# A change to a kernel

A Trainium2 kernel in Tile. Each change is traced through the code before it is run; then its result is given, and at the end why.

## The inputs

From the reference program:

~~~python
D_MODEL = 1024
BATCH = 1
SEQ = 256
DEPTH = 2
N_EVEN = (DEPTH + 1) // 2
N_ODD = DEPTH // 2
N_Q_HEADS = 8
N_KV_HEADS = 2
HEAD_DIM = 64
Q_GROUP = N_Q_HEADS // N_KV_HEADS
WINDOW = 128
ATTN_BLOCK = 128
ALIBI_MAX = 8.0
CONV_WIDTH_B = D_MODEL // 2
CONV_GROUPS_B = 8
CONV_K_B = 3
Q_DIM = N_Q_HEADS * HEAD_DIM
KV_DIM = N_KV_HEADS * HEAD_DIM
EVEN_IN = Q_DIM + 2 * KV_DIM + 3 * CONV_WIDTH_B
EVEN_MIX = Q_DIM + CONV_WIDTH_B
EVEN_SPLITS = (Q_DIM, Q_DIM + KV_DIM, Q_DIM + 2 * KV_DIM, Q_DIM + 2 * KV_DIM + CONV_WIDTH_B, Q_DIM + 2 * KV_DIM + 2 * CONV_WIDTH_B)
LRU_WIDTH = D_MODEL
LRU_HEADS = 8
LRU_HEAD_DIM = LRU_WIDTH // LRU_HEADS
CONV_K_C = 4
LRU_C = 8.0
D_FF = (D_MODEL * 7) // 2
N_EXPERTS = 8
TOP_K = 2
MOE_BLOCK = 128
NORM_EPS = 1e-6
NEG_INF = -1e30
MIX_WIDTH = D_MODEL
FOX_HEADS = MIX_WIDTH // (4 * HEAD_DIM)
MOBA_HEADS = MIX_WIDTH // (4 * HEAD_DIM)
RWKV_HEADS = MIX_WIDTH // (2 * HEAD_DIM)
FOX_WIDTH = FOX_HEADS * HEAD_DIM
RWKV_DECAY_LORA = 64
def setup_inputs(seed=0):
    out = dict(first_inputs(seed))
    for name, value in second_inputs(seed + 1).items():
        if name != "x":
            out[name + "_2"] = value
    return out
def setup_inputs(seed=0):
    import zlib
    import numpy as np
    out = dict(_drawn_inputs(seed))
    spreads = {}
    factors = {'hy_q_gain': 6.197,
     'hy_k_gain': 3.004,
     'rg_gate_a_b': 6.388,
     'rg_gate_x_b': 8.0,
     'ffn1_norm_2': 4.118,
     'mix_norm_2': 2.913,
     'fox_q_gain_2': 8.0,
     'fox_k_gain_2': 8.0,
     'moba_q_gain_2': 8.0,
     'moba_k_gain_2': 8.0,
     'rwkv_k_k_2': 7.026,
     'rwkv_ln_w_2': 6.002,
     'rwkv_ln_b_2': 5.882,
     'xattn_norm_2': 8.0,
     'xattn_mem_norm_2': 8.0,
     'xattn_q_gain_2': 8.0,
     'xattn_k_gain_2': 8.0,
     'ffn2_norm_2': 5.72}
    for name, (base, spread) in spreads.items():
        noise = np.random.default_rng([zlib.crc32(name.encode()), seed]).standard_normal(out[name].shape)
        drawn = base * np.exp(spread * noise) if base else spread * noise
        out[name] = __import__('jax').numpy.asarray(drawn.astype(out[name].dtype))
    for name, factor in factors.items():
        out[name] = (out[name] * factor).astype(out[name].dtype)
    return out
~~~

## The kernel

This version passes the check below. Parts that the changes do not touch are left out, as marked.

~~~python
import math
from contextlib import ExitStack, contextmanager, nullcontext
import concourse.bass as bass
import concourse.tile as tile
from concourse import mybir
FT = mybir.dt.float32
FR = mybir.dt.float32r
I32 = mybir.dt.int32
AF = mybir.ActivationFunctionType
OP = mybir.AluOpType
AX = mybir.AxisListType
P = 128
S = 256
D = 1024
KT = D // P
SLOTS = {"":19,"f":11,"g":14}
FILL = ((2,2,3,1),(4,0,3,1),(4,0,3,1),(4,0,3,1),(4,0,3,1))
FILL0 = 0
RING = 6
AHEAD = 5
SPLIT = 1
WHI = 6
PFILL = (10,6,4,0)
SFILL = 1
XFILL = 3
LG = (4, 4, 4, 4)
LF = (0, 0, 1, 11)
EPS = 1e-6
NEG = -1e30
class Norm:
    def __init__(self, K, x, gcol, raw=False):
        self.K, self.gcol, self.raw = K, gcol, raw
        self.xv = x if callable(x) else lambda b, lo, hi: x[:, b, lo:hi]
        self.hT = []
        self.ss = K.work.tile([P, 2, 2], FT, name="ss", tag="ss", bufs=2)
    def half(self, half):
        K, nc, xv = self.K, self.K.nc, self.xv
        if half == 0 and not self.raw:
            hh, hl = (K.v2(K.ring.tile([P, 2048], FR, name=n, tag="ring")) for n in ("hTh", "hTl"))
            self.hT = [(hh[:, k, :], hl[:, k, :]) for k in range(KT)]
        for kk in range(2):
# ... lines 42 to 49 left out
            for j in range(2):
# ... lines 51 to 55 left out
                nc.scalar.activation(t[0], o, AF.Identity, scale=g)
                nc.vector.scalar_tensor_tensor(t[1], o, g, t[0].bitcast(FT), op0=OP.mult, op1=OP.subtract)
        sq = K.w4("sq")
        for b in range(2):
            nc.scalar.activation(sq, xv(b, half * 512, (half + 1) * 512), AF.Square, accum_out=self.ss[:, half, b:b + 1])
    def stats(self):
        K, nc = self.K, self.K.nc
        v = K.work.tile([P, 2], FT, name="nv", tag="nv", bufs=2)
        nc.vector.tensor_tensor(v, self.ss[:, 0], self.ss[:, 1], op=OP.add)
        nc.vector.tensor_scalar(v, v, 1.0 / D, EPS, op0=OP.mult, op1=OP.add)
        self.v = v
        self.r = K.work.tile([P, 2], FT, name="rstd", tag="rstd", bufs=4)
        K.rsqrt(self.r, v, 2)
    def rows(self):
        K, nc = self.K, self.K.nc
        pr = K.ps("pr", tag="acc")
        for b in range(2):
            nc.tensor.transpose(pr[:, b * P:(b + 1) * P], self.r[:, b:b + 1].to_broadcast([P, P]), K.ident)
        self.rbc = K.work.tile([P, S], FT, name="rbc", tag="rbc", bufs=2)
        nc.vector.tensor_copy(self.rbc, pr[:, :S])
    def start(self, loads):
        K = self.K
# ... lines 78 to 82 left out
        for half in range(2):
            for i, t in enumerate(loads):
                for j in range(t[0][0].shape[-1] // P):
                    for k in range(4 * half, 4 * half + 4):
                        K.mm3(p[i][:, j * S:(j + 1) * S], [u[:, j * P:(j + 1) * P] for u in t[k]], self.hT[k],
                              False, k == KT - 1 and (j + 1) * P == t[0][0].shape[-1])
                if half == 0 and i == 0:
                    self.half(1)
                    self.stats()
        self.rows()
        return p
class Kern:
    def __init__(self, ctx, tc, a):
        self.tc, self.nc, self.a = tc, tc.nc, a
        self.lane = ""
        self.kv, self.aside = {}, {}
        self.table, self.others = None, []
        pool = lambda n, b, **kw: ctx.enter_context(tc.tile_pool(name=n, bufs=b, **kw))
        self.consts = pool("consts", 1)
        self.ring = pool("ring", RING)
        self.whi = pool("whi", WHI)
        self.work = pool("work", 2)
        self.psum = pool("psum", 4, space=bass.MemoryType.PSUM)
    def ps(self, name, dtype=FT, tag="ps", shape=(P, 512)):
        tag = self.lane or tag
        return self.psum.tile(list(shape), dtype, name=name, tag=tag, bufs=2)
    @contextmanager
    def on(self, lane):
        self.lane, old = lane, self.lane
        yield
        self.lane = old
    def fill(self, lane, n=None):
        with self.on(lane):
            while self.aside.get(lane) and n != 0:
                if next(self.aside[lane], self) is self:
                    self.aside[lane] = None
                n = None if n is None else n - 1
    def act(self, out, in_, func, **kw):
        i = self.nc.scalar.activation(out, in_, func, **kw)
        if func in (AF.Exp, AF.Ln):
            if self.table:
                self.behind(i, self.table)
        else:
            self.others.append(i)
    def behind(self, i, before):
        self.tc.add_manual_dep(i.ins, before.ins.name, mybir.DependencyInfo(
            mybir.DependencyClass.NoSync, mybir.DependencyReason.DATA), reason="tables")
    def logs(self):
        self.table = self.nc.scalar.preload_act_table_set("natural_log_exp_and_others")
        for i in self.others:
            self.behind(self.table, i)
        self.others = []
    def wload(self, w, k0, nk, c0, nc_, pieces=1, between=None):
        return self.wsplit(self.wfetch(w, k0, nk, c0, nc_, pieces, between), nk, nc_)
    def wfetch(self, w, k0, nk, c0, nc_, pieces=1, between=None):
        nc = self.nc
        src = w[k0 * P:(k0 + nk) * P, c0:c0 + nc_].rearrange("(k p) c -> p k c", p=P)
        t = self.ring.tile([P, 2048], FT, name="wt", tag="ring")
        tv, q = t[:, :nk * nc_].rearrange("p (k c) -> p k c", c=nc_), nk // pieces
        for i in range(pieces):
            nc.sync.dma_start(tv[:, i * q:(i + 1) * q], src[:, i * q:(i + 1) * q])
            if between and i == 0:
                between()
        return t
    def wsplit(self, t, nk, nc_):
        nc = self.nc
        out = []
        step = max(1, 1024 // nc_)
        for k in range(0, nk, step):
            n = min(step, nk - k)
            h = self.whi.tile([P, 1024], FR, name="wh", tag="whi")
            lo = self.whi.tile([P, 1024], FR, name="wl", tag="wlo")
            m, s = slice(0, n * nc_), slice(k * nc_, (k + n) * nc_)
            nc.scalar.activation(h[:, m], t[:, s], AF.Copy)
            nc.vector.tensor_tensor(lo[:, m], t[:, s], h.bitcast(FT)[:, m], op=OP.subtract)
            out += [[u[:, i * nc_:(i + 1) * nc_] for u in (h, lo)] for i in range(n)]
        return out
    def mm3(self, out, l, r, first, last):
        nc = self.nc
        nc.tensor.matmul(out, l[0], r[0], start=first, stop=False)
        nc.tensor.matmul(out, l[0], r[1], start=False, stop=False)
        nc.tensor.matmul(out, l[1], r[0], start=False, stop=last)
    def setup(self):
        nc, c = self.nc, self.consts
        jp = c.tile([P, P], FT, name="jp")
        nc.gpsimd.iota(jp, pattern=[[1, P]], base=0, channel_multiplier=-1, allow_small_or_imprecise_dtypes=True)
        self.jp = jp
        self.ident = c.tile([P, P], FT, name="ident")
        nc.vector.tensor_scalar(self.ident, jp, 0.0, None, op0=OP.is_equal)
        self.ones = c.tile([P, P], FT, name="ones")
        nc.vector.memset(self.ones, 1.0)
        self.bones = c.tile([P, P], FT, name="bones")
# ... lines 175 to 177 left out
        self.zero = c.tile([1, P], FR, name="zero")
        nc.vector.tensor_scalar(self.zero, jp[0:1, 0:1].to_broadcast([1, P]), 0.0, None, op0=OP.mult)
        self.magic = c.tile([P, 16], I32, name="magic")
        nc.vector.memset(self.magic, 0x5F1FFFF9)
    def pack(self, name, specs, dma):
        nc = self.nc
        st = self.w4("rows", P)
        if any(ap.shape[1] % P and ap.shape[1] != 64 for _, ap in specs):
            nc.gpsimd.memset(st, 0.0)
        col = self.consts.tile([P, sum(len(keys) * -(-ap.shape[1] // P) for keys, ap in specs)], FT, name=name)
        r = 0
        out = {}
        for keys, ap in specs:
# ... lines 191 to 195 left out
            elif n % P == 0:
                dma.dma_start(st[r:r + m * k, :], ap.rearrange("m (k c) -> (m k) c", c=P))
            else:
                for i in range(m):
                    s = r + i * k
# ... lines 201 to 209 left out
    def first_columns(self):
        self.colN = self.pack("colN", [(["norm_mix0", "norm_mix1"], self.a["norm_mix"])], self.nc.sync)
    def block1_columns(self):
        a = self.a
        self.colA = self.pack("colA", [
            (["norm_ffn0", "norm_ffn1"], a["norm_ffn"]),
            ([f"hy_conv{k}" for k in range(3)], a["hy_conv_w"][0]),
            (["hy_q_gain"], a["hy_q_gain"]), (["hy_k_gain"], a["hy_k_gain"])], self.nc.sync)
    def block2_columns(self):
# ... lines 219 to 226 left out
        for key in ("w0", "a0", "k_k", "k_a", "r_k", "ln_w", "ln_b"):
            v = a[f"rwkv_{key}_2"]
            spec.append((two(key), v.rearrange("l h d -> l (h d)") if key == "r_k" else v))
        self.colC = self.pack("colC", spec, self.nc.gpsimd)
    def rsqrt(self, out, v, n, rep=1):
        nc = self.nc
        t = self.work.tile([P, 2, 8], FT, name="nwt", tag="nwt", bufs=4)
        g = self.work.tile([P, 8], I32, name="nwg", tag="nwg", bufs=4)
        nc.vector.tensor_scalar(g[:, :n], v.bitcast(I32), 1, None, op0=OP.arith_shift_right)
        nc.vector.tensor_tensor(g[:, :n], self.magic[:, :n], g[:, :n], op=OP.subtract)
        y = g[:, :n].bitcast(FT)
        for i, (a, b) in enumerate(((1.68191391, -0.703952253), (1.5, -0.5))):
            nc.vector.tensor_tensor(t[:, 0, :n], y, y, op=OP.mult)
            nc.vector.scalar_tensor_tensor(t[:, 0, :n], t[:, 0, :n], b, v, op0=OP.mult, op1=OP.mult)
            o, u = out if i else t[:, 1, :n], t[:, 0, :n]
            if i and rep > 1:
                u, y = (z[:, :, None].to_broadcast([P, n, rep]) for z in (u, y))
            nc.vector.scalar_tensor_tensor(o, u, a, y, op0=OP.add, op1=OP.mult)
            y = o
    def advance(self):
        self.cur = self.subs.pop(0) if self.subs else None
        return next(self.cur) if self.cur else None
    def go(self, x, subs, out):
        self.subs, self.out = subs, out
        n = self.advance()
        n.half(0)
        while self.cur:
            cur = self.cur
            for _ in cur:
                pass
            assert cur is not self.cur
    def store(self, x, h):
        o = self.out.rearrange("(b p) d -> p b d", p=P)
        self.nc.sync.dma_start(o[:, :, h * 512:(h + 1) * 512], x[:, :, h * 512:(h + 1) * 512])
    def out_acc(self):
        t = [self.ps("acc", tag=g) for g in ("f", "f", "g", "g")]
        return [[t[2 * h + b] for h in range(2)] for b in range(2)]
    def out_chunk(self, acc, lhs, w, first):
        for _ in self.out_chunky(acc, lhs, w, first):
            pass
    def out_chunky(self, acc, lhs, w, first):
        for i in range(len(lhs)):
            for b in range(2):
                for h in range(2):
                    self.mm3(acc[b][h], [t[:, b * P:(b + 1) * P] for t in lhs[i]],
                             [u[:, h * 512:(h + 1) * 512] for u in w[i]], first and i == 0, False)
                    yield
    def finish(self, x, acc, lhs, w, scale, first=False):
        nc = self.nc
        n = len(lhs)
        nxt = self.advance()
        def mm(h, b):
            for i in range(n):
                self.mm3(acc[b][h], [t[:, b * P:(b + 1) * P] for t in lhs[i]],
                         [u[:, h * 512:(h + 1) * 512] for u in w[i]], first and i == 0, i == n - 1)
        def add(h, b):
            xv = x[:, b, h * 512:(h + 1) * 512]
            nc.vector.scalar_tensor_tensor(xv, acc[b][h], scale if isinstance(scale, float) else scale[:, b:b + 1], xv,
                                           op0=OP.mult, op1=OP.add)
        for b in range(2):
# ... lines 287 to 289 left out
        if nxt:
            nxt.half(0)
        else:
            self.store(x, 0)
        mm(1, 1)
        for b in range(2):
            add(1, b)
        if not nxt:
            self.store(x, 1)
    def w4(self, name, n=512, dt=FT, bufs=None):
        assert n <= 512
        return self.work.tile([P, n], dt, name=name, tag="s" + self.lane, bufs=SLOTS[self.lane])
    def proj2(self, w, c0, hT, name, load=None, tag="ps"):
        t = load or self.wload(w, 0, KT, c0, 256)
        p = self.ps(name, tag=tag)
        for j in range(2):
            for k in range(KT):
                self.mm3(p[:, j * S:(j + 1) * S], [u[:, j * P:(j + 1) * P] for u in t[k]], hT[k], k == 0, k == KT - 1)
        return p
    def proj2y(self, w, c0, hT, name):
        t = self.wload(w, 0, KT, c0, 256)
        p = self.ps(name)
        for j in range(2):
            for k in range(KT):
                self.mm3(p[:, j * S:(j + 1) * S], [u[:, j * P:(j + 1) * P] for u in t[k]], hT[k], k == 0, k == KT - 1)
                if k % 2:
                    yield
        return p
    def bc2(self, r):
        return r[:, None, :].to_broadcast([P, 2, S])
    @staticmethod
    def v2(t):
        return t.rearrange("p (j s) -> p j s", s=S)
    def split2(self, src, hh, hl):
        self.nc.scalar.activation(hh, src, AF.Copy)
        self.nc.vector.tensor_tensor(hl, src, hh.bitcast(FT), op=OP.subtract)
    def headnorm(self, q, n, width):
        sq = self.w4("hn_sq")
        self.nc.scalar.activation(sq[:, :n * S], q, AF.Square)
        return self.head_rsqrt(sq, n, width, 1.0 / width, EPS)
    def token_rsqrt(self, sq, width, nv):
# ... lines 331 to 333 left out
        for i in range(2 * n):
            nc.tensor.matmul(p[:, i * h:(i + 1) * h], sq[i // 4][:, i % 4 * P:(i % 4 + 1) * P],
                             self.bones[:, 0:P:64] if h == 2 else self.ones[:, 0:1], start=True, stop=True)
        e = self.work.tile([P, 2], FT, name="hn_e", tag="hn_e", bufs=2)
        nc.vector.tensor_scalar(e, nv, EPS, None, op0=OP.mult)
        t = self.work.tile([P, 2 * n * h], FT, name="tn_t", tag="tn_t", bufs=2)
# ... lines 340 to 344 left out
    def head_rsqrt(self, v, n, width, scale, eps, op=OP.add):
# ... lines 346 to 348 left out
        for i in range(2 * n):
            nc.tensor.matmul(p[:, i * h:(i + 1) * h], v[:, i * P:(i + 1) * P],
                             self.bones[:, 0:P:64] if h == 2 else self.ones[:, 0:1], start=True, stop=True)
        t = self.work.tile([P, 8], FT, name="hn_t", tag="hn_t", bufs=4)
        nc.vector.tensor_scalar(t[:, :m], p[:, :m], scale, eps, op0=OP.mult, op1=op)
        if h == 1:
            self.rsqrt(t[:, :m], t[:, :m], m)
        else:
            self.rsqrt(v[:, :n * S].rearrange("p (m c) -> p m c", c=width), t[:, :m], m, width)
        for i in range(2 * n):
            l = t[:, i:i + 1].to_broadcast([P, P]) if h == 1 else v[:, i * P:(i + 1) * P]
            nc.tensor.transpose(p[:, i * P:(i + 1) * P], l, self.ident)
        return p[:, :n * S]
    def ffn(self, x, gcol, wg, g0, wu, u0, wd, F, scale, hooks={}):
        nc = self.nc
        n = Norm(self, x, gcol())
        load = lambda c: [self.wload(wg, 0, KT, g0 + c, 256), self.wload(wu, 0, KT, u0 + c, 256)]
        t = load(0)
        yield n
# ... lines 368 to 370 left out
        if scale != 1.0:
            rs = self.work.tile([P, 2], FT, name="rs", tag="rs", bufs=2)
            nc.vector.tensor_scalar(rs, r, scale, None, op0=OP.mult)
        acc = None
        prev = None
        for c in range(0, F, 256):
            if c:
                t = load(c)
                p = [self.proj2(None, 0, n.hT, "pg", t[i]) for i in range(2)]
            t1 = self.v2(self.w4("ft1"))
            nc.vector.tensor_tensor(t1, self.v2(p[0]), self.bc2(rbc), op=OP.mult)
            self.act(t1, t1, AF.Silu)
            hid = self.mul_split(p[1], t1.rearrange("p j s -> p (j s)"))
            if c // 256 in hooks:
                hooks[c // 256]()
            if prev is not None:
                acc = acc or self.out_acc()
                self.out_chunk(acc, prev, self.wload(wd, (c - 256) // P, 2, 0, D), c == 256)
            prev = [[u[:, j * S:(j + 1) * S] for u in hid] for j in range(2)]
        self.finish(x, acc, prev, self.wload(wd, (F - 256) // P, 2, 0, D), rs)
    def mul_split(self, a, b):
        nc = self.nc
        t = self.w4("ms")
        nc.vector.tensor_tensor(t, a, b, op=OP.mult)
        hh = self.w4("msh", dt=FR)
        hl = self.w4("msl", dt=FR)
        nc.scalar.activation(hh, t, AF.Copy)
        nc.vector.tensor_tensor(hl, t, hh.bitcast(FT), op=OP.subtract)
        return hh, hl
    def outproj(self, x, parts, scale):
        acc = self.out_acc()
        for i, (lhs, w) in enumerate(parts[:-1]):
            self.out_chunk(acc, lhs, w(), i == 0)
        self.finish(x, acc, parts[-1][0], parts[-1][1](), scale, len(parts) == 1)
    def attn4(self, *args, **kw):
        g = self.attn4y(*args, **kw)
        while True:
            try:
                next(g)
            except StopIteration as e:
                return e.value
    def attn4y(self, Q, K, V, bias, sink=None, extra=None, y=None):
        nc = self.nc
        y = y or (self.w4("ayh", dt=FR), self.w4("ayl", dt=FR))
        S_, P_ = [None] * 4, [None] * 4
        def scores(h):
# ... lines 417 to 426 left out
            sm = self.work.tile([P, 4, 2], FT, name="at_m", tag="at_m", bufs=4)
# ... lines 428 to 443 left out
        def transposed(h):
            pp = self.ps("pp", tag="acc")
            for i in range(3):
                nc.tensor.transpose(pp[:, i * P:(i + 1) * P], S_[h][:, i * P:(i + 1) * P], self.ident)
            P_[h] = self.w4("at_pt", 384)
            nc.scalar.activation(P_[h], pp[:, :384], AF.Copy)
        def values(t):
            yp = self.ps("yp", tag="acc")
            for b in range(2):
                for kb in range(b + 1):
                    for hh in range(2):
                        i = b + kb
                        nc.tensor.matmul(yp[hh * 64:hh * 64 + 64, b * P:(b + 1) * P], V(t, hh, kb),
                                         P_[2 * t + hh][:, i * P:(i + 1) * P], start=kb == 0, stop=kb == b)
            self.split2(yp[:, :S], *[u[:, t * S:(t + 1) * S] for u in y])
# ... lines 459 to 463 left out
    def tok_major(self, v, n, name):
        nc = self.nc
        out = self.w4(name, 2 * n * P)
        o = out.rearrange("p (b c) -> p b c", b=2)
        for b in range(2):
            p = self.ps("tm", tag="acc")
            for t in range(n):
                nc.tensor.transpose(p[:, t * P:(t + 1) * P], v[:, t * S + b * P:t * S + (b + 1) * P], self.ident)
            nc.scalar.activation(o[:, b], p[:, :n * P], AF.Copy)
        return o
    def hybrid(self, x, second):
# ... lines 475 to 480 left out
        C = self.colA
# ... lines 482 to 490 left out
        sinks = self.work.tile([P, 8], FT, name="sinks", tag="sinks", bufs=1)
        nc.gpsimd.dma_start(sinks, a["hy_sinks"][0:1].to_broadcast([P, 8]))
        gq = self.work.tile([P, 1], FT, name="gq", tag="gq", bufs=1)
# ... lines 494 to 508 left out
        def query(pr):
            q1 = qn[pr]
            nc.vector.tensor_tensor(self.v2(q1), self.v2(pq[pr]), self.bc2(rbc), op=OP.mult)
            rq = self.headnorm(q1, 2, 64)
            nc.vector.scalar_tensor_tensor(q1, q1, gq, rq, op0=OP.mult, op1=OP.mult)
        def attention(pr):
            def bias(s, sp, t, hh):
                h = 4 * pr + 2 * t + hh
                nc.vector.scalar_tensor_tensor(s, dn, 2.0 ** -(h + 1), sp, op0=OP.mult, op1=OP.add)
            return self.attn4y(lambda t: qn[pr][:, t * S:(t + 1) * S], lambda t: kd[:, pr * S:(pr + 1) * S],
                               lambda t, hh, b: vt[:, b, pr * 64:pr * 64 + 64], bias,
                               sink=lambda t, hh: sinks[:, 4 * pr + 2 * t + hh:4 * pr + 2 * t + hh + 1], y=ys[pr])
# ... lines 521 to 532 left out
        def attend(pr):
            out[pr] = yield from attention(pr)
        self.aside["g"], self.aside["f"] = attend(0), attend(1)
        def step(k=None):
            for lane in "gf":
                self.fill(lane, k)
# ... lines 539 to 564 left out
    def lru_setup(self):
# ... lines 566 to 571 left out
        c = self.consts.tile([P, 2, 8], FT, name="lruc")
        t = self.work.tile([P, 5, 8], FT, name="lrut", tag="lrut", bufs=1)
# ... lines 574 to 588 left out
    def lru(self, x):
# ... lines 590 to 596 left out
        TS = lambda j: slice(j * S, (j + 1) * S)
        Y = []
        def gates():
            for pr in range(4):
                p = yield from self.proj2y(w, pr * 256, hT, "py")
                Y.append(self.w4("lru_y"))
                nc.vector.tensor_tensor(self.v2(Y[pr]), self.v2(p), self.bc2(rbc), op=OP.mult)
        self.aside = {"f": self.memory(0) if "mem_2" in a else None, "g": gates()}
        G = [self.wload(a[f"rg_gate_{k}_w"][0].rearrange("h i j -> (h i) j"), 0, KT, 0, P) for k in "ax"]
        XC, RG, IG = [], [], []
# ... lines 607 to 630 left out
        TH = []
# ... lines 632 to 641 left out
        last = [nc.scalar.activation(th, th, AF.Sqrt, scale=-1.0) for th in TH][-1]
        for lane in "gf":
            self.fill(lane)
        parts = []
        for pr in range(4):
# ... lines 647 to 652 left out
            nc.vector.tensor_tensor_scan(XC[pr], aa, th, 0.0, op0=OP.mult, op1=OP.add)
            self.behind(nc.scalar.activation(Y[pr], Y[pr], AF.Gelu_apprx_tanh), last)
            y = self.mul_split(Y[pr], XC[pr])
            parts.append(([[u[:, TS(j)] for u in y] for j in range(2)], lambda pr=pr: self.wload(wo, 2 * pr, 2, 0, D)))
        self.outproj(x, parts, 1.0)
    NE = 8
    FE = 3584
    def moe_setup(self):
        nc, c = self.nc, self.consts
        self.iota = c.tile([P, P], FT, name="iota")
        nc.gpsimd.iota(self.iota, pattern=[[1, P]], base=0, channel_multiplier=0, allow_small_or_imprecise_dtypes=True)
        self.desc = c.tile([P, 2, 8], FT, name="desc")
        nc.gpsimd.iota(self.desc, pattern=[[0, 2], [-1, 8]], base=8, channel_multiplier=0,
                       allow_small_or_imprecise_dtypes=True)
        self.wr = c.tile([P, KT, self.NE], FT, name="wr")
        nc.gpsimd.dma_start(self.wr, self.a["moe_router"][0].rearrange("(k p) e -> p k e", p=P))
    def route(self, x, n):
# ... lines 670 to 673 left out
        small = lambda n, k=8: self.work.tile([P, 2, k], FT, name="r_" + n, tag="r_" + n, bufs=1)
# ... lines 675 to 694 left out
        e = small("e", 1)
        nc.vector.tensor_tensor(e, m[:, :, 1:2], m[:, :, 0:1], op=OP.subtract)
        nc.scalar.activation(e, e, AF.Exp)
        nc.vector.tensor_scalar(g[:, :, 1:2], e, 1.0, None, op0=OP.add)
        nc.vector.reciprocal(g[:, :, 0:1], g[:, :, 1:2])
        nc.vector.tensor_tensor(g[:, :, 1:2], e, g[:, :, 0:1], op=OP.mult)
        M, G = small("M"), small("G")
# ... lines 702 to 705 left out
        before = self.w4("before", P)
        nc.vector.tensor_scalar(before, self.jp, 0.0, None, op0=OP.is_gt)
# ... lines 708 to 713 left out
        most = self.work.tile([P, 1], FT, name="most", tag="most", bufs=1)
        nc.vector.tensor_tensor(tot[:, 1], tot[:, 0], tot[:, 1], op=OP.add)
        nc.vector.tensor_reduce(most, tot[:, 1], axis=AX.X, op=OP.max)
        nc.vector.tensor_tensor(rk, rk, p[:, 0:16].rearrange("p (b e) -> p b e", b=2), op=OP.add)
        nc.vector.tensor_tensor(rk[:, 1], rk[:, 1], tot[:, 0], op=OP.add)
        mi = self.work.tile([P, 1], I32, name="mosti", tag="mosti", bufs=1)
        nc.vector.tensor_copy(mi, most)
        self.G, self.rank, self.most = G, rk, mi
        xs = []
        for b in range(2):
            xs.append([])
            for h in range(2):
                hi = self.w4("xsh", dt=FR)
                nc.scalar.activation(hi, x[:, b, h * 512:(h + 1) * 512], AF.Identity, scale=r[:, b:b + 1])
                xs[b].append(hi)
        self.xs, self.xr = xs, r
    def lows(self, x):
        xs = []
        for b in range(2):
            xs.append([])
            for h in range(2):
                lo = self.w4("xsl", dt=FR)
                self.nc.vector.scalar_tensor_tensor(lo, x[:, b, h * 512:(h + 1) * 512], self.xr[:, b:b + 1],
                                                    self.xs[b][h].bitcast(FT), op0=OP.mult, op1=OP.subtract)
                xs[b].append((self.xs[b][h], lo))
        return xs
    def pair(self, e0, off, gcol, xs):
        nc = self.nc
        oh = []
        for b in range(2):
            o = self.w4("oneh", 256, dt=FR)
            for i in range(2):
                nc.vector.tensor_scalar(o[:, i * P:(i + 1) * P], self.iota, float(off),
# ... lines 747 to 750 left out
        for kk in range(KT // 2):
            p = self.ps("pxg", tag="f")
            for j in range(2):
                k = 2 * kk + j
                n = 0
                for b in range(2):
                    for part in range(2):
                        nc.tensor.matmul(p[:, j * S:(j + 1) * S], xs[b][k // 4][part][:, (k % 4) * P:(k % 4 + 1) * P],
                                         oh[b], start=n == 0, stop=n == 3)
                        n += 1
            hi, lo = self.w4("xgh", dt=FR), self.w4("xgl", dt=FR)
            for j in range(2):
                k = 2 * kk + j
                sl = slice(j * S, (j + 1) * S)
                nc.scalar.activation(hi[:, sl], p[:, sl], AF.Identity, scale=gcol[:, k:k + 1])
                nc.vector.scalar_tensor_tensor(lo[:, sl], p[:, sl], gcol[:, k:k + 1], hi.bitcast(FT)[:, sl],
                                               op0=OP.mult, op1=OP.subtract)
                xg.append((hi[:, sl], lo[:, sl]))
        p = self.ps("pot", tag="f")
        for i in range(2):
            for b in range(2):
                nc.tensor.transpose(p[:, (i * 2 + b) * P:(i * 2 + b + 1) * P], oh[b].bitcast(FT)[:, i * P:(i + 1) * P],
                                    self.ident)
        t = self.w4("onehT", dt=FR)
        nc.scalar.activation(t, p, AF.Copy)
        oT = [t[:, :256], t[:, 256:]]
        p = self.ps("pgs", tag="f")
# ... lines 778 to 780 left out
                                 self.G[:, b, e0 + i:e0 + i + 1], start=b == 0, stop=b == 1)
        gs = self.work.tile([P, 2], FT, name="gs", tag="gs", bufs=2)
        nc.vector.tensor_copy(gs, p[:, :2])
        return xg, gs, oT
    def expert(self, x, e, xg, gs, oT, end, ahead):
        nc, a = self.nc, self.a
        wg, wu, wd = (a[n][0, e] for n in ("moe_w_gate", "moe_w_up", "moe_w_down"))
        i = e % 2
        lhs = [[u[:, i * P:(i + 1) * P] for u in t] for t in xg]
        ya, prev = None, None
        for c in range(0, self.FE + 512, 512):
            if c < self.FE:
                pg, pu = self.ps("pg"), self.ps("pu")
                for q, w in ((pg, wg), (pu, wu)):
                    for kh in range(2):
                        t = ahead.pop(0) if ahead else self.wfetch(w, 4 * kh, 4, c, 512)
                        t = t if isinstance(t, list) else self.wsplit(t, 4, 512)
                        for k in range(4):
                            self.mm3(q, lhs[4 * kh + k], t[k], kh + k == 0, 4 * kh + k == KT - 1)
                s = self.w4("es")
                self.act(s, pg, AF.Silu)
                nc.vector.tensor_tensor(s, pu, s, op=OP.mult)
                pt = self.ps("pt", tag="acc")
                for j in range(4):
                    nc.tensor.transpose(pt[:, j * P:(j + 1) * P], s[:, j * P:(j + 1) * P], self.ident)
                hid = self.w4("eh", dt=FR), self.w4("el", dt=FR)
                self.split2(pt, *hid)
            if prev is not None:
                if ya is None:
                    ya = [self.ps("ya", tag="g") for _ in range(2)]
                k0 = (c - 512) // P
                for kh in range(2):
                    t = self.wload(wd, k0 + 2 * kh, 2, 0, D)
                    for h in range(2):
                        for k in range(2):
                            kt = k0 + 2 * kh + k
                            self.mm3(ya[h], [u[:, (2 * kh + k) * P:(2 * kh + k + 1) * P] for u in prev],
                                     [u[:, h * 512:(h + 1) * 512] for u in t[k]], kt == 0, kt == self.FE // P - 1)
            prev = hid
        nxt = None
        for h in range(2):
            y = self.w4("yh", dt=FR), self.w4("yl", dt=FR)
            nc.scalar.activation(y[0], ya[h], AF.Identity, scale=gs[:, i:i + 1])
            nc.vector.scalar_tensor_tensor(y[1], ya[h], gs[:, i:i + 1], y[0].bitcast(FT), op0=OP.mult, op1=OP.subtract)
            for b in range(2):
                p = self.ps("psc", tag="f")
# ... lines 827 to 829 left out
                nc.vector.tensor_tensor(xv, p, xv, op=OP.add)
            if end and h == 0:
                nxt = self.advance()
                if nxt:
                    nxt.half(0)
            if end and not nxt:
                self.store(x, h)
    def experts(self, x, off, gcol, end, ahead):
        xs = []
        def inputs():
            if not xs:
                with self.on(""):
                    xs.extend(self.lows(x))
            return xs
        for e0 in range(0, self.NE, 2):
            with self.on("g") if e0 // 2 % 2 else nullcontext():
                t = self.pair(e0, off, gcol, inputs)
            for i in range(2):
                self.expert(x, e0 + i, *t, end and e0 + i == self.NE - 1, ahead)
    def moe(self, x):
        gcol = self.colA["norm_ffn1"]
        n = Norm(self, x, gcol, raw=True)
        yield n
        ahead = [self.wfetch(self.a[("moe_w_gate", "moe_w_up")[i // 2 % 2]][0, 0], i % 2 * 4, 4, i // 4 * 512, 512)
                 for i in range(AHEAD)]
        self.route(x, n)
        ahead[:SPLIT] = [self.wsplit(t, 4, 512) for t in ahead[:SPLIT]]
        most = self.nc.values_load(self.most[0:1, 0:1], min_val=0, max_val=S)
        with self.tc.If(most > P):
            ts = [u[:, :1].bitcast(FT) for t in ahead[:SPLIT] for j in (0, 2) for u in t[j]] + ahead[SPLIT:]
            kept = self.work.tile([1, len(ts)], FT, name="kept", tag="kept", bufs=1)
# ... lines 861 to 864 left out
    def block2_setup(self):
        nc, c = self.nc, self.consts
        px = self.w4("px", P, dt=I32).rearrange("p (i c) -> p i c", c=32)
        nc.gpsimd.iota(px[:, 0], pattern=[[0, 32]], base=0, channel_multiplier=1)
        nc.gpsimd.iota(px[:, 1], pattern=[[1, 32]], base=0, channel_multiplier=0)
        self.diag2 = c.tile([P, 2], I32, name="diag2")
# ... lines 871 to 877 left out
        for m in (1, 2, 4, 8, 16):
            t = c.tile([P, 32], I32, name=f"lvl{m}")
            w = self.work.tile([P, 32], FT, name="lw", tag="lw", bufs=2)
            nc.vector.tensor_tensor(w, pf[:, 0], pf[:, 1], op=OP.is_lt if m == 1 else OP.is_gt)
            nc.vector.scalar_tensor_tensor(w, pf[:, 2], float(m), w, op0=OP.is_ge, op1=OP.mult)
            nc.vector.scalar_tensor_tensor(t, pf[:, 2], float(2 * m), w, op0=OP.is_lt, op1=OP.mult)
            self.lvl.append(t)
        self.eye32 = c.tile([P, 32], FT, name="eye32")
        nc.vector.tensor_scalar(self.eye32, pf[:, 2], 0.0, None, op0=OP.is_equal)
        self.reset = c.tile([P, S], FT, name="reset")
        nc.vector.memset(self.reset, 1.0)
        nc.vector.memset(self.reset[:, 0:S:64], 0.0)
        self.mask3 = c.tile([P, 3, P], FT, name="mask3")
# ... lines 891 to 893 left out
        self.sel = c.tile([P, 4], FT, name="sel")
# ... lines 895 to 898 left out
    def rope_setup(self):
# ... lines 900 to 909 left out
        fcol = self.work.tile([P, 1], FT, name="fcol", tag="fcol", bufs=1)
# ... lines 911 to 924 left out
        self.sin = c.tile([P, S], FT, name="sin")
        self.cos = c.tile([P, S], FT, name="cos")
# ... lines 927 to 930 left out
        self.rotm = c.tile([P, P], FT, name="rotm")
# ... lines 932 to 936 left out
    def memory(self, l):
        nc, a, C = self.nc, self.a, self.colB
        wkv = a["xattn_w_kv_2"][l]
        mt = self.ring.tile([P, 2048], FT, name="mem", tag="ring").rearrange("p (b d) -> p b d", b=2)
# ... lines 941 to 957 left out
        for kh in range(2):
# ... lines 959 to 970 left out
    def xattn(self, x, l):
# ... lines 972 to 982 left out
        gq = self.work.tile([P, 1], FT, name="xgq", tag="xgq", bufs=1)
# ... lines 984 to 990 left out
        def scores(h):
# ... lines 992 to 996 left out
            sm = self.work.tile([P, 3, 2], FT, name="x_m", tag="x_m", bufs=4)
# ... lines 998 to 1007 left out
        def transposed(h):
            pp = self.ps("xpp", tag="g")
            for b in range(2):
                for kb in range(2):
                    nc.tensor.transpose(pp[:, kb * S + b * P:kb * S + (b + 1) * P],
                                        S_[h][:, b * S + kb * P:b * S + (kb + 1) * P], self.ident)
            P_[h] = self.w4("xpt")
            nc.scalar.activation(P_[h], pp, AF.Copy)
        def values(pr):
            yp = self.ps("xyp")
            for j in range(2):
                h = 2 * pr + j
                for kb in range(2):
                    nc.tensor.matmul(yp[:, j * S:(j + 1) * S], vs[kb][:, h * P:(h + 1) * P],
                                     P_[h][:, kb * S:(kb + 1) * S], start=kb == 0, stop=kb == 1)
            y = self.w4("xyh", dt=FR), self.w4("xyl", dt=FR)
            self.split2(yp, *y)
            parts.append(([[u[:, j * S:(j + 1) * S] for u in y] for j in range(2)],
                          lambda: self.wload(wo, 2 * pr, 2, 0, D)))
# ... lines 1027 to 1032 left out
    Z_FOX, Z_MOBA, Z_RWKV = 0, 772, 1540
    def softmax_heads(self, l, hT, rbc, c0, qg, kg, rope, bias=None, extra=None, sums=None):
        nc = self.nc
        w = self.a["mix_w_in_2"][l]
        g8 = self.work.tile([P, 1], FT, name="g8", tag="g8", bufs=2)
# ... lines 1038 to 1062 left out
            def bias(s, sp, t, hh):
                nc.vector.tensor_tensor(s, sp, mk, op=OP.add)
        return self.attn4y(lambda t: q[:, t * S:(t + 1) * S], lambda t: k[:, t * S:(t + 1) * S],
                           lambda t, hh, b: vt[:, b, t * P + hh * 64:t * P + hh * 64 + 64], bias, extra=extra)
    def fox(self, l, hT, rbc):
# ... lines 1068 to 1075 left out
        fb = self.work.tile([4, 1], FT, name="fb", tag="fb", bufs=2)
# ... lines 1077 to 1079 left out
        ct = self.work.tile([P, 2, 4], FT, name="fct", tag="fct", bufs=2)
        nc.vector.tensor_tensor(z, p[:4, :S], rbc[:4], op=OP.mult)
        def sums():
            nc.vector.tensor_scalar(z, z, fb, None, op0=OP.add)
            nc.vector.scalar_tensor_tensor(u, z, -1.0, z, op0=OP.mult, op1=OP.max)
            self.act(u, u, AF.Exp, scale=-1.0)
            self.act(u, u, AF.Ln, bias=1.0)
            nc.vector.scalar_tensor_tensor(z, z, 0.0, u, op0=OP.min, op1=OP.subtract)
            nc.vector.tensor_tensor_scan(c[:4], self.ones[:4, 0:1].to_broadcast([4, S]), z, 0.0, op0=OP.mult, op1=OP.add)
            nc.vector.tensor_copy(c[64:68], c[:4])
            p = self.ps("pct", tag="acc")
            for b in range(2):
                nc.tensor.transpose(p[:, b * 4:b * 4 + 4], c[:4, b * P:(b + 1) * P], self.ident[:4, :4])
            nc.vector.tensor_copy(ct, p[:, :8].rearrange("p (b h) -> p b h", b=2))
        mk = self.mask3.rearrange("p i k -> p (i k)")
        def extra(o, t, hh, b):
            r = slice(hh * 64, hh * 64 + 4)
            nc.tensor.matmul(o, self.sel[r, 2 * t + hh:2 * t + hh + 1].to_broadcast([4, P]), c[r, :(b + 1) * P],
                             start=True, stop=False)
        def bias(s, sp, t, hh):
            h = 2 * t + hh
            for b in range(2):
                o = slice(b * P, b * P + (b + 1) * P)
                nc.vector.scalar_tensor_tensor(s[:, o], sp[:, o], ct[:, b, h:h + 1], mk[:, o], op0=OP.add, op1=OP.add)
        return (yield from self.softmax_heads(l, hT, rbc, self.Z_FOX, C[f"fox_q{l}"], C[f"fox_k{l}"], False, bias, extra,
                                              sums))
    def moba(self, l, hT, rbc):
        C = self.colB
        return (yield from self.softmax_heads(l, hT, rbc, self.Z_MOBA, C[f"moba_q{l}"], C[f"moba_k{l}"], True))
    def rwkv_small(self, l):
        nc, a, C = self.nc, self.a, self.colC
        d = {}
        om = self.work.tile([P, 24], FT, name="om", tag="om", bufs=2)
# ... lines 1113 to 1121 left out
    def rwkv(self, l, hT, rbc, plo, pk0, done):
# ... lines 1123 to 1125 left out
        V = nc.vector
        mu, om = C[f"mu{l}"], d["om"]
        pc = lambda key, i: C[f"{key}{l}"][:, i:i + 1]
        HALF = lambda i: slice(i * 64, i * 64 + 64)
        TS = lambda j: slice(j * S, (j + 1) * S)
        def shifted(p, n, m0, name, rows=P):
            z, f = self.w4(name + "z"), self.w4(name)
            for j in range(n):
                V.tensor_tensor(z[:rows, TS(j)], p[:rows, TS(j)], rbc[:rows], op=OP.mult) if n == 1 else None
            if n == 2:
                V.tensor_tensor(self.v2(z), self.v2(p), self.bc2(rbc), op=OP.mult)
            for j in range(n):
                i = m0 + j
                nc.scalar.activation(f[:rows, TS(j)], z[:rows, TS(j)], AF.Identity, scale=om[:rows, i:i + 1])
                o = f[:rows, j * S + 1:(j + 1) * S]
                V.scalar_tensor_tensor(o, z[:rows, j * S:(j + 1) * S - 1], mu[:rows, i:i + 1], o, op0=OP.mult, op1=OP.add)
            return f
        pk1 = self.proj2(w, z0 + 768, hT, "pk", tag="f")
        lo = shifted(plo, 1, 12, "lo")
        self.act(lo[:64, :S], lo[:64, :S], AF.Tanh)
        self.fill("g", PFILL[0])
        def key(tp, p):
            k = shifted(p, 2, 4 + 2 * tp, "k")
            sq = self.w4("kksq")
            for j in range(2):
                nc.scalar.activation(sq[:, TS(j)], k[:, TS(j)], AF.Square, scale=pc("k_k", 2 * tp + j))
            return k, self.head_rsqrt(sq, 2, 64, 1.0, 1e-24, OP.max)
# ... lines 1153 to 1168 left out
        cmid = self.work.tile([P, 4, 2], FT, name="cmid", tag="cmid", bufs=2)
        cend = self.work.tile([P, 4, 2], FT, name="cend", tag="cend", bufs=2)
# ... lines 1171 to 1193 left out
        BE, KA, KS = [], [], []
        AR = [self.w4("ar").rearrange("p (b i s) -> p b i s", b=2, i=2) for _ in range(4)]
# ... lines 1196 to 1219 left out
        def rest():
# ... lines 1221 to 1236 left out
            g2 = self.ring.tile([P, 2, 512], FT, name="g2", tag="ring")
# ... lines 1238 to 1264 left out
        vt = lambda t, hh, b: VT[t // 2][:, b, (t % 2) * P + hh * 64:(t % 2) * P + hh * 64 + 64]
        def gram(lst, i, name, also=None, tag="acc", lane=""):
            res = []
            for hh in range(2):
# ... lines 1269 to 1287 left out
        GRP = [slice(g * 32, g * 32 + 32) for g in range(4)]
# ... lines 1289 to 1293 left out
        ND = pair("ND")
        def first(hh, tp, p):
            us = slice(4 * tp, 4 * tp + 4)
            for r in GRP:
                nc.scalar.activation(u3(ND[hh])[r, us], p.rearrange("p (n s) -> p n s", n=4)[r, :, r], AF.Copy)
            if tp:
                V.copy_predicated(u3(T2_[hh]), self.lvl[0][:, None, :].to_broadcast([P, 8, 32]), u3(ND[hh]))
                V.transpose(TI[hh], T2_[hh])
        NT = gram(BE, 0, "gN", first)
        nt = lambda t, hh, b: NT[hh][t // 2][:, t % 2, b]
        tb = [(u, u // 2, u % 2) for u in range(8)]
        for m in range(1, 5):
            n = 2 ** m
            cols = lambda x_: x_.rearrange("p (u q s c) -> p u q s c", s=2, c=n, u=x_.shape[-1] // 32)[:, :, :, 0, :]
            X = pair("X")
# ... lines 1309 to 1326 left out
        X = pair("X")
        TT = [self.w4("TT") for _ in range(2)]
# ... lines 1329 to 1371 left out
        GB = [gram_b(0)]
# ... lines 1373 to 1385 left out
        for b in range(2):
            R = self.w4("R")
# ... lines 1388 to 1418 left out
            if b == 0:
# ... lines 1420 to 1425 left out
                fac = self.work.tile([P, 4, 1], FT, name="fac", tag="fac", bufs=2)
# ... lines 1427 to 1476 left out
        def softmaxes():
            done["fox"] = yield from (yield from self.fox(l, hT, rbc))
            done["moba"] = yield from (yield from self.moba(l, hT, rbc))
            with self.on(""):
                done["acc"] = self.out_acc()
            for i, (name, k0) in enumerate((("fox", 0), ("moba", 6))):
                yield from self.out_chunky(done["acc"], done[name], ld(k0)(), i == 0)
# ... lines 1484 to 1486 left out
        for lane in "gf":
# ... lines 1488 to 1490 left out
STAGES = {
# ... lines 1492 to 1505 left out
def NEEDS(stages):
    base = {"norm_mix", "norm_ffn", "hy_conv_w", "hy_q_gain", "hy_k_gain"}
    if any("_" in s for s in stages):
        base |= set(BLOCK2)
    return sorted(base | {n for s in stages for n in STAGES[s.split("_")[0]]})
def build(tc, a, out, stages):
    with ExitStack() as ctx:
        K = Kern(ctx, tc, a)
        nc = tc.nc
        x = K.work.tile([P, 2, D], FT, name="x", tag="x", bufs=1)
        def load(h):
            nc.sync.dma_start(x[:, :, h * 512:(h + 1) * 512],
                              a["x"][0].rearrange("(b p) d -> p b d", p=P)[:, :, h * 512:(h + 1) * 512])
# ... lines 1519 to 1560 left out
ORDER = ["hybrid", "ffn0", "lru", "moe", "f1_0", "mix_0", "xa_0", "f2_0", "f1_1", "mix_1", "xa_1", "f2_1"]
def kernel(**inputs):
# ... lines 1563 to 1567 left out
    for name in NEEDS(ORDER) + ["x"]:
        v = np.ascontiguousarray(inputs[name])
        arrays[f"in_{name}"] = v
        aps[name] = nc.dram_tensor(f"in_{name}", v.shape, mybir.dt.from_np(v.dtype), kind="ExternalInput").ap()
    out = nc.dram_tensor("out", (1, S, D), FT, kind="ExternalOutput").ap()
# ... lines 1573 to 1577 left out
~~~

## The check

Each version is built for the chip and then run in the instruction-level simulator with its race detector on. The run must end, and the outputs must be finite and agree with the reference within bounds. A version can fail by a data race, a semaphore race, a deadlock, NaN or inf, wrong values, a read of memory that it has not written, or a refusal by the build. The simulator fills memory that was never written with NaN and refuses most reads of bytes that still belong to an earlier tile. Tile gives a tile its slot at its first write; tiles of one tag take their slots in the order in which the code first writes them, while other ready work may be reordered; a deadlock over slots is found when the kernel is built.

## Change 1, to the kernel above

~~~diff
--- before.py
+++ after.py
@@ -119,6 +119,7 @@
                 n = None if n is None else n - 1
     def act(self, out, in_, func, **kw):
         i = self.nc.scalar.activation(out, in_, func, **kw)
+        self.last_act = i
         if func in (AF.Exp, AF.Ln):
             if self.table:
                 self.behind(i, self.table)
@@ -126,7 +127,7 @@
             self.others.append(i)
     def behind(self, i, before):
         self.tc.add_manual_dep(i.ins, before.ins.name, mybir.DependencyInfo(
-            mybir.DependencyClass.NoSync, mybir.DependencyReason.DATA), reason="tables")
+            mybir.DependencyClass.NoSync, mybir.DependencyReason.DATA), reason="order")
     def logs(self):
         self.table = self.nc.scalar.preload_act_table_set("natural_log_exp_and_others")
         for i in self.others:
@@ -144,7 +145,7 @@
             if between and i == 0:
                 between()
         return t
-    def wsplit(self, t, nk, nc_):
+    def wsplit(self, t, nk, nc_, after=None):
         nc = self.nc
         out = []
         step = max(1, 1024 // nc_)
@@ -153,8 +154,12 @@
             h = self.whi.tile([P, 1024], FR, name="wh", tag="whi")
             lo = self.whi.tile([P, 1024], FR, name="wl", tag="wlo")
             m, s = slice(0, n * nc_), slice(k * nc_, (k + n) * nc_)
-            nc.scalar.activation(h[:, m], t[:, s], AF.Copy)
-            nc.vector.tensor_tensor(lo[:, m], t[:, s], h.bitcast(FT)[:, m], op=OP.subtract)
+            i = nc.scalar.activation(h[:, m], t[:, s], AF.Copy)
+            j = nc.vector.tensor_tensor(lo[:, m], t[:, s], h.bitcast(FT)[:, m], op=OP.subtract)
+            if after and k == after[0]:
+                for own, first in ((i, after[1]), (j, after[2])):
+                    if first is not None:
+                        self.behind(own, first)
             out += [[u[:, i * nc_:(i + 1) * nc_] for u in (h, lo)] for i in range(n)]
         return out
     def mm3(self, out, l, r, first, last):
@@ -787,19 +792,21 @@
         wg, wu, wd = (a[n][0, e] for n in ("moe_w_gate", "moe_w_up", "moe_w_down"))
         i = e % 2
         lhs = [[u[:, i * P:(i + 1) * P] for u in t] for t in xg]
-        ya, prev = None, None
+        ya, prev, mul = None, None, None
         for c in range(0, self.FE + 512, 512):
             if c < self.FE:
                 pg, pu = self.ps("pg"), self.ps("pu")
                 for q, w in ((pg, wg), (pu, wu)):
                     for kh in range(2):
                         t = ahead.pop(0) if ahead else self.wfetch(w, 4 * kh, 4, c, 512)
-                        t = t if isinstance(t, list) else self.wsplit(t, 4, 512)
+                        late = (2, None, mul) if q is pg and kh == 0 and mul is not None else None
+                        t = t if isinstance(t, list) else self.wsplit(t, 4, 512, late)
                         for k in range(4):
                             self.mm3(q, lhs[4 * kh + k], t[k], kh + k == 0, 4 * kh + k == KT - 1)
                 s = self.w4("es")
                 self.act(s, pg, AF.Silu)
-                nc.vector.tensor_tensor(s, pu, s, op=OP.mult)
+                silu = self.last_act
+                mul = nc.vector.tensor_tensor(s, pu, s, op=OP.mult)
                 pt = self.ps("pt", tag="acc")
                 for j in range(4):
                     nc.tensor.transpose(pt[:, j * P:(j + 1) * P], s[:, j * P:(j + 1) * P], self.ident)
@@ -810,7 +817,7 @@
                     ya = [self.ps("ya", tag="g") for _ in range(2)]
                 k0 = (c - 512) // P
                 for kh in range(2):
-                    t = self.wload(wd, k0 + 2 * kh, 2, 0, D)
+                    t = self.wsplit(self.wfetch(wd, k0 + 2 * kh, 2, 0, D), 2, D, (0, silu, None) if kh and c < self.FE else None)
                     for h in range(2):
                         for k in range(2):
                             kt = k0 + 2 * kh + k
~~~

### Trace

1. The diff, hunk by hunk.
 - `act` gains `self.last_act = i`: Python state only.
 - `behind` changes its `reason` text from "tables" to "order".
 - `wsplit` gains `after=None`, keeps its two instructions as `i` and `j`, and for `k == after[0]` may call `behind(own, first)`. Tiles touched: `wh` (tag "whi") and `wl` (tag "wlo"), shapes unchanged.
 - `expert` starts with `mul = None`, builds `late = (2, None, mul)` for the gate weights with `kh == 0`, stores `silu` and `mul`, and passes `late` to `wsplit`.
 - The down-projection load becomes `wsplit(wfetch(...), 2, D, (0, silu, None) if kh and c < self.FE else None)`.
 - No tile, tag, bank, DMA or engine operation is added. Only ordering edges are new.

2. Does `last_act` name the right instruction? `self.act(s, pg, AF.Silu)` is followed at once by `silu = self.last_act`. Inside `act` the activation is stored before either branch runs, and Silu goes to `self.others.append(i)` as before. Other lanes run `act` only when `fill` advances them, and nothing stands between the two lines. So `silu` is this chunk's Silu on ScalarE.

3. Which way does the edge point? `behind(i, before)` calls `add_manual_dep(i.ins, before.ins.name, ...)`. The existing caller in `logs` is `self.behind(self.table, i)` for each earlier `i`, which puts the table load behind earlier activations. `act` itself puts an Exp behind `self.table`. So the first argument waits for the second. In `wsplit`, `own` is the new copy or subtract and `first` is an instruction traced earlier.

4. First trip of `expert`, c = 0. `mul` is None, so `late` is None and `wsplit` sees `after=None`. `prev` is None, so the down block is skipped and `silu` is not read before it has a value. After the chunk, `silu` and `mul` hold chunk 0's instructions.

5. Second trip, c = 512. For `q is pg`, kh = 0, `late = (2, None, mul0)`. `wsplit(t, 4, 512, late)` has step = 1024 // 512 = 2, so k takes 0 and 2. At k = 2 the pairs are (i, None), skipped, and (j, mul0), which adds one edge. For kh = 1 and for `pu`, `late` is None. The Silu and product of chunk 512 then replace `silu` and `mul`.
 In the down block k0 = 0. At kh = 0 `after` is None; at kh = 1 it is (0, silu512, None). `wsplit(t, 2, 1024, ...)` has step 1, so k takes 0 and 1, and at k = 0 the copy `i` goes behind silu512. The constants 2 and 0 are both values that k really takes.

6. Middle and last trips. At c = 1536 the pattern repeats with mul1024 and silu1536. At c = 3584, `c < self.FE` is false (FE = 3584 = 7 × 512), so no gate chunk is split; `kh and c < self.FE` gives None and the stale `silu` is not used. A new expert call starts again with `mul = None`, so no edge made here crosses from one expert into another.

7. Can prefetched weights break the new call? `ahead` has AHEAD = 5 entries: i = 0..3 are gate and up at c = 0, and i = 4 is gate rows 0..3 at c = 512. Only `ahead[:1]` is converted to a list, and it is popped at c = 0 with `late` None. Entry 4 is an ordinary tile when popped at c = 512, so it goes through `wsplit` with the edge. A `t` that is a list simply bypasses the call. The edit does not alter the pop order.

8. Is a NoSync edge enough, or does it hide a needed wait? Pairs: `j` and `mul` are both `nc.vector.tensor_tensor`, so one VectorE queue; `i` and `silu` are both `nc.scalar.activation`, so one ScalarE queue. The Trainium skill states that the ScalarE and VectorE queues are strict FIFO, although issue order alone does not make data visible. No data passes along these edges: `mul` reads `pu` and `s` and writes `s` (tag "s" or a lane variant), while `j` reads `t` and `h` and writes `lo` (tag "wlo"). `silu` reads `pg` and writes `s`; `i` reads `t` and writes `h`. The operands are disjoint, so the edge neither replaces a data edge between the pair nor has to carry one. Existing data waits are still traced from the accesses.

9. Can the edges close a cycle? Candidate: mul(c) needs pu(c), which needs the up weights of chunk c in whi/wlo slots. Those slots are first written before the down weights of that trip and before the gate weights of c + 512. An expert chunk takes 4 tiles for gate, 4 for up and 4 for down per tag, in that order, over 6 slots. The subtract held by mul(c) lies in gate(c + 512), four down tiles later, so nothing that mul(c) requires sits behind it.
 For silu(c): it needs pg(c) from gate(c), traced before both up(c) and the down tiles. The held copy is the third down tile. The matmuls into `ya` that use it come after, and silu(c) does not read `ya`.
 Ring slots: a held `j` keeps its `wt` tile longer. With 6 slots, later fetches wait, but the fetches that feed pg(c) and pu(c) are earlier in the tag order and already hold theirs.

10. Could the PSUM rotation add a backward arc? `pg` and `pu` use tag "ps", or "f"/"g" only if a lane is active. In `experts` the `on("g")` block covers `pair`, not `expert`. With two "ps" slots, pg(c + 512) waits for silu(c), and pu(c + 512) for mul(c). Both arcs point backward in the code, as the new ones do. `ya` holds the two "g" slots to the end of the expert, and neither Silu nor the product waits for them. Every new arc runs from a later traced instruction to an earlier one, so program order remains a valid order and no cycle appears.

11. Is a held `h` or `lo` consumed unwritten? `mm3` reads `l`/`r` pieces from `out`, which is appended after both instructions of the step, unchanged. The edge calls come before the append and change no view. `wload` was `wsplit(wfetch(w, ..., pieces=1, between=None), nk, nc_)`; the replacement passes the same k0, 2, 0, D and uses the same defaults, so bytes and indices agree.

12. Conditional blocks: in `moe` the lines after `tc.If(most > P)` are left out, so where the experts are called there is not shown. Each edge stays within one `expert` call, whose printed body opens no block, so both ends lie in the same region. The return of a VectorE builder is newly used through `.ins`; the code uses `.ins` only on ScalarE results, so that uniformity is the remaining small uncertainty.

13. Weighing: no arithmetic, space or address changes, and no synchronisation is removed. The riskiest new arc is the subtract of gate(c + 512) behind mul(c); it is closed by mul(c) depending only on tiles first written earlier, and by both sitting on VectorE. The forecast is that the version passes.

Verdict before the run: it passes the check (chance of passing: 92 in 100).

### Result

The version deadlocked.

~~~text
DeadlockException: Deadlock detected!
Tile es_5385 (needed by I-5386, InstActivation from kernel.py::121) is waiting for a slot of tag 's' of pool 'work' (bufs=19); all of that tag's slots are held by eh_5291, el_5292, onehT_5184, xgh_5128, xgh_5143, xgh_5158, xgh_5173, xgl_5129, xgl_5144, xgl_5159, xgl_5174, xsh_5065, xsh_5067, xsh_5069, xsh_5071, xsl_5111, xsl_5113, xsl_5115, xsl_5117.
Tile wt_5467 (needed by I-5468, InstDMACopy from kernel.py::144) is waiting for a slot of tag 'ring' of pool 'ring' (bufs=6); all of that tag's slots are held by wt_4958, wt_4960, wt_4962, wt_4964, wt_5421, wt_5445.
If the tiles on a line above must be live at the same time, raise bufs= for their tag or give some of them another tag.
  line 1580, in kernel: with tile.TileContext(nc) as tc:
~~~

## Trying a fix

`es_5385` belongs to the trip c = 512. The 19 "s" slots hold four each of `xsh`, `xsl`, `xgh`, `xgl`, one `onehT`, and chunk 0's `eh_5291` and `el_5292`. Only that last pair can free a slot, after the down matmuls traced later in the same trip. Counting tiles and instructions from `es_5385` makes `wt_5421` the down load of kh = 1; its first copy now stands behind the Silu through `(0, silu, None)`. That copy waits for the Silu, the Silu for a slot, and the slot for matmuls fed by that copy. `wt_5445`, gate of c = 1024, waits on the product, so `wt_5467` is a consequence. A repair that keeps the Silu edge must let `es` get its slot without the down matmuls. Tag "sg" holds nine tiles of `pair` at most during an expert, of 14; a twentieth "s" slot would cost space.

~~~diff
--- before.py
+++ after.py
@@ -804,5 +804,6 @@
                         for k in range(4):
                             self.mm3(q, lhs[4 * kh + k], t[k], kh + k == 0, 4 * kh + k == KT - 1)
-                s = self.w4("es")
+                with self.on("g"):
+                    s = self.w4("es")
                 self.act(s, pg, AF.Silu)
                 silu = self.last_act
~~~

`es` rotates in "sg" and is released by its own transposes, so the Silu and the product no longer wait for `eh` and `el` of the chunk before. Those two still wait for the down matmuls, which now need nothing from them. Both new edges stay and no space is added. The risk is long-lived "sg" tiles from left-out lines: `pair` already needs 11 of the 14 at once, while an expert needs nine plus `es`, so passing is likely. Chance of passing: 87 in 100.

The patched version passed the check.

The run confirms that moving `es` to tag "sg" removes the wait, so the patch cures the fault; the patched version was not run on a chip. Both new edges remain. What it gives up is a small overlap: the two `oneh` tiles of a `pair` in lane "g" can now be first written only after the last `es` of the expert before. The other "sg" tiles of that `pair` already had to wait that long, because its `pxg` takes a PSUM slot of tag "g", and both of those are held by `ya`. One sentence of the try needs a correction: it is `eh` and `el` of the same trip as `es` that wait for the down matmuls and that those matmuls do not need, while the pair of the chunk before is what they read. That left-out lines leave enough "sg" slots was a guess, which the pass bears out for this build.

## Why change 1 failed

The deciding rule is in the message: a tile waits while all its tag's slots are held. Tile hands out the slots of one tag in code order, and an ordering edge gets no exception from that. Before the change nothing tied the kh = 1 copy to the Silu, so the down block could run ahead of it and free a slot for `es`.

On a chip. The build stops while the instructions are being ordered, so no program exists and nothing reaches a chip.

The trace in hindsight. Step 10 is the step that went wrong: "Every new arc runs from a later traced instruction to an earlier one, so program order remains a valid order and no cycle appears." It assumed that program order fits the slots. The kernel before the change already depended on leaving that order: with 17 long-lived tiles in `SLOTS[""]` = 19, the Silu of c = 512 has to wait for down matmuls that the code writes later.

Step 9 asked what silu(c) reads ("silu(c) does not read `ya`") and walked the whi and ring slots, but never the slot that silu(c) writes. A count of the "s" tiles in the printed `route`, `lows`, `pair` and `expert` shows the wait.

Step 13 named the subtract behind mul(c) as the riskiest arc, and that edge stayed in the patched version, which passed. Its ground, "mul(c) depending only on tiles first written earlier", is false for change 1 as it stood: from c = 512 on, the product reads what the Silu writes, and the Silu's slot needs down matmuls that read `wh` and `wl` tiles first written later in the code. For the same reason step 10 is wrong that neither Silu nor the product waits for the slots of `ya`, since those down matmuls write `ya`. Its remark that no space changes is true but does not help, since the Silu edge removed the freedom that the tight tag needed.

To carry over. When a change adds an ordering edge in Tile, count the held slots of the tag that the earlier instruction, or one that it waits for, writes, and check whether freeing one needs the instruction now placed behind it. That program order satisfies the new edge is not enough when the kernel already relies on reordering to get a slot.
